# A change to a kernel

A Trainium2 kernel in Tile. Each change is traced through the code before it is run; then its result is given, and at the end why.

## The inputs

From the reference program:

~~~python
D_MODEL = 2048
BATCH = 1
SEQ = 256
DEPTH = 2
CHUNK = 64
EPS = 1e-6
D_POOL = D_MODEL // 2
POOL_WINDOWS = (2, 4, 8, 16)
N_POOL_GROUPS = len(POOL_WINDOWS)
POOL_GROUP = D_POOL // N_POOL_GROUPS
D_CONV = D_MODEL // 2
CONV_K = 31
D_AB_IN = D_POOL + 2 * D_CONV
D_SHORT = D_MODEL
SHORT_K = 3
D_FF = 4 * D_MODEL
N_EVEN = (DEPTH + 1) // 2
N_ODD = DEPTH // 2
kernel_name = "hybrid_pool_conformer_shortconv_trunk"
_drawn_inputs = setup_inputs
def setup_inputs(seed: int = 0) -> dict:
    key = jax.random.key(seed)
    ks = jax.random.split(key, 20)
    f32 = jnp.float32
    def nrm(k, shape, scale):
        return jax.random.normal(k, shape, f32) * scale
    def gain(k, shape):
        return 1.0 + 0.02 * jax.random.normal(k, shape, f32)
    return {
        "x": jax.random.normal(ks[0], (BATCH, SEQ, D_MODEL), f32),
        "mix_pre_g": gain(ks[1], (DEPTH, D_MODEL)),
        "mix_post_g": gain(ks[2], (DEPTH, D_MODEL)),
        "ffn_pre_g": gain(ks[3], (DEPTH, D_MODEL)),
        "ffn_post_g": gain(ks[4], (DEPTH, D_MODEL)),
        "ab_w_in": nrm(ks[5], (N_EVEN, D_MODEL, D_AB_IN), D_MODEL ** -0.5),
        "pool_w": nrm(ks[6], (N_EVEN, N_POOL_GROUPS, POOL_GROUP, POOL_GROUP), POOL_GROUP ** -0.5),
        "pool_scale": 1.0 + 0.1 * jax.random.normal(ks[7], (N_EVEN, D_POOL), f32),
        "conv_w": nrm(ks[8], (N_EVEN, CONV_K, D_CONV), CONV_K ** -0.5),
        "conv_b": nrm(ks[9], (N_EVEN, D_CONV), 0.02),
        "conv_ln_g": gain(ks[10], (N_EVEN, D_CONV)),
        "conv_ln_b": nrm(ks[11], (N_EVEN, D_CONV), 0.02),
        "ab_w_out": nrm(ks[12], (N_EVEN, D_POOL + D_CONV, D_MODEL), (D_POOL + D_CONV) ** -0.5),
        "sc_w_in": nrm(ks[13], (N_ODD, D_MODEL, 3 * D_SHORT), D_MODEL ** -0.5),
        "sc_conv_w": nrm(ks[14], (N_ODD, SHORT_K, D_SHORT), SHORT_K ** -0.5),
        "sc_w_out": nrm(ks[15], (N_ODD, D_SHORT, D_MODEL), D_SHORT ** -0.5),
        "ffn_w1": nrm(ks[16], (DEPTH, D_MODEL, D_FF), D_MODEL ** -0.5),
        "ffn_w2": nrm(ks[17], (DEPTH, D_FF, D_MODEL), D_FF ** -0.5),
    }
def setup_inputs(seed=0):
    import zlib
    import numpy as np
    out = dict(_drawn_inputs(seed))
    spreads = {}
    factors = {'ffn_pre_g': 2.874,
     'ffn_post_g': 3.341,
     'conv_ln_g': 14.47,
     'conv_ln_b': 14.358,
     'mix_post_g': 2.958,
     'pool_scale': 5.002}
    for name, (base, spread) in spreads.items():
        noise = np.random.default_rng([zlib.crc32(name.encode()), seed]).standard_normal(out[name].shape)
        drawn = base * np.exp(spread * noise) if base else spread * noise
        out[name] = __import__('jax').numpy.asarray(drawn.astype(out[name].dtype))
    for name, factor in factors.items():
        out[name] = (out[name] * factor).astype(out[name].dtype)
    return out
~~~

## The kernel

This version passes the check below.

~~~python
from contextlib import ExitStack
import numpy as np
import concourse.bass as bass
import concourse.tile as tile
from concourse import mybir
from concourse.masks import make_identity
from concourse._compat import with_exitstack
F32 = mybir.dt.float32
F32R = mybir.dt.float32r
BF16 = mybir.dt.bfloat16
AF = mybir.ActivationFunctionType
ALU = mybir.AluOpType
P = 128
D = 2048
T = 256
NT = T // P
KT = D // P
CB = 512
NCB = D // CB
DFF = 4 * D
DP = D // 2
PG = DP // 4
CONV_K = 31
HALO = CONV_K - 1
WINDOWS = (2, 4, 8, 16)
EPS = 1e-6
@with_exitstack
def trunk_kernel(
    ctx: ExitStack,
    tc: tile.TileContext,
    x, mix_pre_g, mix_post_g, ffn_pre_g, ffn_post_g, ab_w_in, pool_w, pool_scale,
    conv_w, conv_b, conv_ln_g, conv_ln_b, ab_w_out, sc_w_in, sc_conv_w, sc_w_out,
    ffn_w1, ffn_w2, pool_win, inv_cnt, out,
):
    nc = tc.nc
    pe, act, dve, pool = nc.tensor, nc.scalar, nc.vector, nc.gpsimd
    cst = ctx.enter_context(tc.tile_pool(name="cst", bufs=1))
    wp = ctx.enter_context(tc.tile_pool(name="wp", bufs=9))
    xp = ctx.enter_context(tc.tile_pool(name="xp", bufs=4))
    ap_ = ctx.enter_context(tc.tile_pool(name="ap", bufs=3))
    mp = ctx.enter_context(tc.tile_pool(name="mp", bufs=2))
    tp = ctx.enter_context(tc.tile_pool(name="tp", bufs=6))
    sp = ctx.enter_context(tc.tile_pool(name="sp", bufs=8))
    ps_g = ctx.enter_context(tc.tile_pool(name="ps_g", bufs=4, space=bass.MemoryType.PSUM))
    ps_t = ctx.enter_context(tc.tile_pool(name="ps_t", bufs=2, space=bass.MemoryType.PSUM))
    ps_c = ctx.enter_context(tc.tile_pool(name="ps_c", bufs=2, space=bass.MemoryType.PSUM))
    uid = [0]
    def nm(s):
        uid[0] += 1
        return f"{s}_{uid[0]}"
    def t512(shape=(P, CB), dt=F32):
        return tp.tile(list(shape), dt, tag="t512", name=nm("t"))
    def small(n=1):
        return sp.tile([P, n], F32, tag="sm", name=nm("sm"), padded_shape=[P, 4])
    def psg():
        return ps_g.tile([P, CB], F32, tag="g", name=nm("pg"))
    def pst():
        return ps_t.tile([P, CB], F32, tag="t", name=nm("pt"))
    xs = [cst.tile([P, D], F32, tag=f"x{t}", name=f"x{t}") for t in range(NT)]
    def load_x(t, c):
        cs = slice(c * CB, (c + 1) * CB)
        nc.sync.dma_start(xs[t][:, cs], x[t * P : (t + 1) * P, cs])
    ident = cst.tile([P, P], F32, tag="ident", name="ident")
    make_identity(nc, ident)
    ones = cst.tile([P, P], F32, tag="ones", name="ones")
    pool.memset(ones, 1.0 / DP)
    eps_t = cst.tile([P, 1], F32, tag="eps", name="eps_t")
    pool.memset(eps_t, EPS)
    par = cst.tile([P, 96 + 48 + 248], F32, tag="par", name="par")
    offs = {}
    def par_load(keyed, col, eng=pool):
        rows = t512()[:, :P]
        n = 0
        for key, v in keyed:
            offs.setdefault(key, col + n)
            eng.dma_start(rows[n : n + v.shape[0], :], v)
            n += v.shape[0]
        def tr():
            p = pst()
            pe.transpose(p[:, :n], rows[:n, :], ident[:n, :n])
            act.copy(par[:, col : col + n], p[:, :n])
        return tr
    def chan_rows(src):
        return src.rearrange("l (k p) -> (l k) p", p=P)
    def pcol(key, i):
        o = offs[key] + i
        return par[:, o : o + 1]
    specs = []
    def add_seg(w, k0, nk, c0):
        ids = []
        for k in range(k0, k0 + nk, 2):
            specs.append(
                (w[k * P : (k + 2) * P, c0 : c0 + CB].rearrange("(j p) n -> p j n", p=P), 2)
            )
            ids.append(len(specs) - 1)
        return ids
    seg = {}
    w0 = ab_w_in[0]
    for key, c0 in (("v0", DP), ("g0", 2 * DP), ("v1", DP + CB), ("g1", 2 * DP + CB),
                    ("u0", 0), ("u1", CB)):
        seg[key] = add_seg(w0, 0, KT, c0)
    seg["pw"] = []
    for h in range(2):
        specs.append((pool_w[0, 2 * h : 2 * h + 2].rearrange("g (c p) e -> p (g c) e", p=P), 4))
        seg["pw"].append(len(specs) - 1)
    for h in range(2):
        for cb in range(2):
            seg.setdefault(f"o{cb}a", []).extend(add_seg(ab_w_out[0], 4 * h, 4, cb * CB))
    for cb in (2, 3):
        seg[f"o{cb}a"] = add_seg(ab_w_out[0], 0, 8, cb * CB)
    for cb in (2, 3, 0, 1):
        seg[f"o{cb}b"] = add_seg(ab_w_out[0], 8, 8, cb * CB)
    NE = 8
    def add_ffn(l):
        for e in range(NE):
            for c in range(2):
                seg[f"f1_{l}_{e}_{c}"] = add_seg(ffn_w1[l], 0, KT, (2 * e + c) * CB)
            for cb in range(NCB):
                seg[f"f2_{l}_{e}_{cb}"] = add_seg(ffn_w2[l], 8 * e, 8, cb * CB)
    add_ffn(0)
    for j in range(4):
        for key, c0 in (("C", D), ("u", 2 * D), ("B", 0)):
            seg[f"s{key}{j}"] = add_seg(sc_w_in[0], 0, KT, c0 + j * CB)
    for cb in range(NCB):
        seg[f"so{cb}"] = add_seg(sc_w_out[0], 0, KT, cb * CB)
    add_ffn(1)
    pool_lo = set()
    for key in ("f1_0_0_0", "sC0", "f1_1_0_0"):
        pool_lo |= set(range(seg[key][0], seg[key][0] + 9))
    wt = {}
    nxt = [0]
    lo_eng = [lambda i: dve]
    def prep_to(i):
        while nxt[0] <= min(i, len(specs) - 1):
            src, nj = specs[nxt[0]]
            raw = wp.tile([P, 2 * CB], F32, tag="raw", name=nm("raw"), bufs=4)
            nc.sync.dma_start(raw.rearrange("p (j n) -> p j n", j=nj), src)
            hi = wp.tile([P, 2 * CB], F32R, tag="whi", name=nm("whi"))
            lo = wp.tile([P, 2 * CB], F32R, tag="wlo", name=nm("wlo"))
            act.copy(hi, raw)
            (pool if nxt[0] in pool_lo else lo_eng[0](nxt[0])).tensor_tensor(lo, raw, hi.bitcast(F32), ALU.subtract)
            wt[nxt[0]] = (hi, lo)
            nxt[0] += 1
    AHEAD = 8
    bg = []
    def run_bg(n=7):
        while bg and n > 0:
            bg.pop(0)()
            n -= 1
    tasks = []
    def later(d, fn):
        tasks.append([d, fn])
    def tick():
        run_bg()
        for task in tasks:
            task[0] -= 1
        while True:
            due = [task for task in tasks if task[0] <= 0]
            if not due:
                break
            tasks.remove(due[0])
            due[0][1]()
    def mms(ps, lhs, ids, k0, start, stop):
        prep_to(ids[-1])
        n = 2 * len(ids)
        for i, c in enumerate(ids):
            if i and i % 2 == 0:
                tick()
            hi, lo = wt[c]
            for j in range(2):
                k = 2 * i + j
                lh, ll = lhs(k0 + k)
                wh = hi[:, j * CB : (j + 1) * CB]
                wl = lo[:, j * CB : (j + 1) * CB]
                pe.matmul(ps, lh, wh, start=start and k == 0, stop=False)
                pe.matmul(ps, lh, wl, start=False, stop=False)
                pe.matmul(ps, ll, wh, start=False, stop=stop and k == n - 1)
        tick()
    def ahead(ids, t):
        n = len(ids)
        prep_to(ids[-1] + (AHEAD // 2 if t == 0 else AHEAD))
    def split_cols(p, col0, dst, scale_cols):
        hi, lo = dst
        for j in range(4):
            pj = p[:, j * P : (j + 1) * P]
            act.activation(hi[:, col0 + j, :], pj, AF.Copy, scale=scale_cols[j])
        for j in range(4):
            pj = p[:, j * P : (j + 1) * P]
            dve.scalar_tensor_tensor(
                lo[:, col0 + j, :], pj, scale_cols[j], hi[:, col0 + j, :].bitcast(F32),
                ALU.mult, ALU.subtract,
            )
    def split_plain(src, hi, lo):
        act.copy(hi, src)
        dve.tensor_tensor(lo, src, hi.bitcast(F32), ALU.subtract)
    def transpose4(src, p):
        for j in range(4):
            pe.transpose(p[:, j * P : (j + 1) * P], src[:, j * P : (j + 1) * P], ident)
    xT = {}
    def new_xT(t):
        for h in range(2):
            xT[t, h] = (
                xp.tile([P, 8, P], F32R, tag="xh", name=nm("xh")),
                xp.tile([P, 8, P], F32R, tag="xl", name=nm("xl")),
            )
    def lhs_x(t):
        def f(k):
            hi, lo = xT[t, k // 8]
            return hi[:, k % 8, :], lo[:, k % 8, :]
        return f
    def norm_chunk(t, c, gkey, gbase):
        p = pst()
        transpose4(xs[t][:, c * CB : (c + 1) * CB], p)
        split_cols(p, 4 * (c % 2), xT[t, c // 2], [pcol(gkey, gbase + 4 * c + j) for j in range(4)])
    def sumsq(parts):
        s = small()
        dve.tensor_reduce(s, parts, mybir.AxisListType.X, ALU.add)
        return s
    def row_ssq(t):
        parts = small(4)
        for c in range(4):
            junk = tp.tile([P, CB], BF16, tag="junk", name=nm("junk"), bufs=2)
            act.activation(junk, xs[t][:, c * CB : (c + 1) * CB], AF.Square,
                           accum_out=parts[:, c : c + 1])
        v = small()
        dve.tensor_scalar(v, sumsq(parts), 1.0 / D, EPS, ALU.mult, ALU.add)
        return v
    def rsqrt(v, y=None, root=None):
        s = small()
        if root:
            root(s)
        else:
            act.activation(s, v, AF.Sqrt)
        y = y or small()
        dve.reciprocal(y, s)
        h = small()
        dve.scalar_tensor_tensor(h, y, v, y, ALU.mult, ALU.mult)
        dve.tensor_scalar(h, h, -0.5, 1.5, ALU.mult, ALU.add)
        dve.tensor_tensor(y, y, h, ALU.mult)
        return y
    ms, rr, nparts = {}, {}, {}
    def row_scale(t):
        rr[t] = sp.tile([P, 1], F32, tag="rr", name=nm("rr"), bufs=4)
        rsqrt(row_ssq(t), rr[t])
    def post_gain(src, l, cb):
        g = mp.tile([P, CB], F32, tag="gp", name=nm("gp"))
        nc.sync.dma_start(g, src[l, cb * CB : (cb + 1) * CB].partition_broadcast(P))
        return g
    def close_row(t, s, nxt_gain, final=False):
        if not final:
            new_xT(t)
        for c in range(4):
            cs = slice(c * CB, (c + 1) * CB)
            if final and c == 0:
                for q in (slice(0, CB // 2), slice(CB // 2, CB)):
                    dve.scalar_tensor_tensor(xs[t][:, q], ms[t][:, q], s, xs[t][:, q],
                                             ALU.mult, ALU.add)
                    nc.sync.dma_start(out[t * P : (t + 1) * P, q], xs[t][:, q])
                continue
            dve.scalar_tensor_tensor(xs[t][:, cs], ms[t][:, cs], s, xs[t][:, cs], ALU.mult, ALU.add)
            if final:
                nc.sync.dma_start(out[t * P : (t + 1) * P, cs], xs[t][:, cs])
            else:
                later(2 + (c + 1) // 2, lambda c=c: norm_chunk(t, c, *nxt_gain))
    for t in range(NT):
        new_xT(t)
    first = par_load((("mix_pre", chan_rows(mix_pre_g)),), 0, act)
    ps_v = [psg(), psg()]
    def first_mm(t, i):
        lhs = lhs_x(t)
        hi, lo = wt[seg["v0"][i]]
        for k in (2 * i, 2 * i + 1):
            lh, ll = lhs(k)
            sl = slice((k % 2) * CB, (k % 2 + 1) * CB)
            pe.matmul(ps_v[t], lh, hi[:, sl], start=k == 0, stop=False)
            pe.matmul(ps_v[t], lh, lo[:, sl], start=False, stop=False)
            pe.matmul(ps_v[t], ll, hi[:, sl], start=False, stop=k == KT - 1)
    def first_norm(t, c):
        norm_chunk(t, c, "mix_pre", 0)
    first()
    for c in range(NCB):
        load_x(0, c)
        if c == 0:
            prep_to(0)
        load_x(1, c)
        first_norm(0, c)
        first_norm(1, c)
        for i in (2 * c, 2 * c + 1):
            prep_to(i)
            for t in range(NT):
                first_mm(t, i)
    rest = [
        par_load((("ffn_pre", chan_rows(ffn_pre_g)), ("conv_b", chan_rows(conv_b)),
                  ("ln_g", chan_rows(conv_ln_g)), ("ln_b", chan_rows(conv_ln_b)),
                  ("pool_scale", chan_rows(pool_scale))), 32),
        par_load((("scw", chan_rows(sc_conv_w[0])),), 96),
        par_load((("cw", chan_rows(conv_w[0])[:124]),), 144),
        par_load((("cw2", chan_rows(conv_w[0])[124:]),), 268),
    ]
    for t in range(NT):
        row_scale(t)
    for i, tr in enumerate(rest):
        later(1 + i, tr)
    pp = mp.tile([P, 8, HALO + T], F32, tag="m", name="pp")
    pool.memset(pp[:, :, :HALO], 0.0)
    cs_ = mp.tile([P, 8, T], F32, tag="m", name="cs_")
    def conv_half(h):
        accs = [ps_c.tile([P, 2, T], F32, tag="c", name=nm("acc")) for _ in range(2)]
        for k in range(CONV_K):
            for i in range(4):
                def op(k=k, i=i):
                    ct = 4 * h + i
                    a = accs[i // 2][:, i % 2, :]
                    src = pp[:, ct, k : k + T]
                    wcol = pcol("cw", k * 8 + ct)
                    if k == 0:
                        dve.tensor_scalar(a, src, wcol, pcol("conv_b", ct), ALU.mult, ALU.add)
                    else:
                        dve.scalar_tensor_tensor(a, src, wcol, a, ALU.mult, ALU.add)
                bg.append(op)
        for i in range(2):
            bg.append(lambda i=i: act.copy(cs_[:, 4 * h + 2 * i : 4 * h + 2 * i + 2, :], accs[i]))
    def gate_t(h, t, gl):
        p = pst()
        transpose4(gl, p)
        act.copy(
            pp[:, 4 * h : 4 * h + 4, HALO + t * P : HALO + (t + 1) * P],
            p.rearrange("p (c n) -> p c n", c=4),
        )
        if t == NT - 1:
            conv_half(h)
    uh, ul = {}, {}
    yT = {}
    pd_, pwin, icnt = {}, [], {}
    def load_pool():
        for s in range(2):
            raw = wp.tile([P, 2 * CB], F32, tag="raw", name=nm("rw"), bufs=4)
            nc.sync.dma_start(raw, pool_win[:, s * 1024 : (s + 1) * 1024])
            w = ap_.tile([P, 2 * CB], F32R, tag="ah" if s == 0 else "al", name=nm("pwin"))
            act.copy(w, raw)
            pwin.append(w)
    def pool_sum(g):
        ic = t512((P, T))
        nc.sync.dma_start(ic, inv_cnt[g * T : (g + 1) * T].partition_broadcast(P))
        p = pst()
        for c in range(2):
            ct = 2 * g + c
            o = p[:, c * T : (c + 1) * T]
            n = 0
            for s in range(2):
                for m in (uh[s], ul[s]):
                    pe.matmul(o, m[:, ct * P : (ct + 1) * P], pwin[s][:, g * T : (g + 1) * T],
                              start=n == 0, stop=n == 3)
                    n += 1
        pd = t512((P, 2, T))
        dve.tensor_tensor(
            pd, p.rearrange("p (c n) -> p c n", c=2),
            ic.unsqueeze(1).to_broadcast([P, 2, T]), ALU.mult,
        )
        ph = tp.tile([P, 2, T], F32R, tag="ph", name=nm("ph"), bufs=2)
        pl = tp.tile([P, 2, T], F32R, tag="pl", name=nm("pl"), bufs=2)
        split_plain(pd, ph, pl)
        pd_[g] = (ph, pl)
    def new_yT(i):
        yT[i] = (
            xp.tile([P, 4, T], F32R, tag="xh", name=nm("yh")),
            xp.tile([P, 4, T], F32R, tag="xl", name=nm("yl")),
        )
    def pool_mix(g):
        ph, pl = pd_[g]
        wh, wl = wt[seg["pw"][g // 2]]
        if g % 2 == 0:
            new_yT(g // 2)
        yh, yl = yT[g // 2]
        q = pst()
        for e in range(2):
            o = q[:, e * T : (e + 1) * T]
            n = 0
            for c in range(2):
                base = ((g % 2) * 2 + c) * 256 + e * P
                sh, sl_ = wh[:, base : base + P], wl[:, base : base + P]
                for a, b in ((sh, ph), (sl_, ph), (sh, pl)):
                    pe.matmul(o, a, b[:, c, :], start=n == 0, stop=n == 5)
                    n += 1
            kt = 2 * g + e
            sc = pcol("pool_scale", kt)
            act.activation(yh[:, kt % 4, :], o, AF.Copy, scale=sc)
            dve.scalar_tensor_tensor(yl[:, kt % 4, :], o, sc, yh[:, kt % 4, :].bitcast(F32),
                                     ALU.mult, ALU.subtract)
    vps = {}
    for t in range(NT):
        vps[t] = ps_v[t]
    for key in ("g0", "v1", "g1", "u0", "u1"):
        h = int(key[1])
        ids = seg[key]
        if key == "g0":
            lo_eng[0] = lambda i: pool
        if key == "u0":
            load_pool()
        for t in range(NT):
            ahead(ids, t)
            ps = psg()
            mms(ps, lhs_x(t), ids, 0, True, True)
            if key[0] == "v":
                vps[t] = ps
            elif key[0] == "g":
                sg = t512()
                act.activation(sg, ps, AF.Sigmoid, scale=rr[t])
                gl = t512()
                dve.scalar_tensor_tensor(gl, vps[t], rr[t], sg, ALU.mult, ALU.mult)
                later(1, lambda h=h, t=t, gl=gl: gate_t(h, t, gl))
            else:
                if h == 0:
                    uh[t] = ap_.tile([P, DP], F32R, tag="ah", name=nm("uh"))
                    ul[t] = ap_.tile([P, DP], F32R, tag="al", name=nm("ul"))
                sl = slice(h * CB, (h + 1) * CB)
                act.activation(uh[t][:, sl], ps, AF.Copy, scale=rr[t])
                dve.scalar_tensor_tensor(
                    ul[t][:, sl], ps, rr[t], uh[t][:, sl].bitcast(F32), ALU.mult, ALU.subtract
                )
        if key[0] == "u":
            prep_to(seg["pw"][-1])
            for i in range(2):
                later(1 + i, lambda g=2 * h + i: pool_sum(g))
                later(3 + i, lambda g=2 * h + i: pool_mix(g))
    def lhs_y(t):
        def f(k):
            hi, lo = yT[k // 4]
            return hi[:, k % 4, t * P : (t + 1) * P], lo[:, k % 4, t * P : (t + 1) * P]
        return f
    def ln_stats(t):
        xc = cs_[:, :, t * P : (t + 1) * P]
        mean = pst()[:, :P]
        for ct in range(8):
            pe.matmul(mean, ones, xc[:, ct, :], start=ct == 0, stop=ct == 7)
        dve.tensor_tensor(xc, xc, mean.unsqueeze(1).to_broadcast([P, 8, P]), ALU.subtract)
        sqs = []
        for h in range(2):
            sq = t512((P, 4, P))
            act.activation(sq, xc[:, 4 * h : 4 * h + 4, :], AF.Square)
            sqs.append(sq)
        later(1, lambda: ln_apply(t, xc, sqs))
    def ln_apply(t, xc, sqs):
        tsl = slice(t * P, (t + 1) * P)
        var = pst()[:, :P]
        for ct in range(8):
            pe.matmul(var, ones, sqs[ct // 4][:, ct % 4, :], start=ct == 0, stop=ct == 7)
        v = t512((P, P))
        dve.tensor_scalar(v, var, EPS, None, ALU.add)
        s = t512((P, P))
        act.activation(s, v, AF.Sqrt)
        y = t512((P, P))
        dve.reciprocal(y, s)
        dve.tensor_tensor(v, v, y, ALU.mult)
        dve.tensor_tensor(v, v, y, ALU.mult)
        dve.tensor_scalar(v, v, -0.5, 1.5, ALU.mult, ALU.add)
        dve.tensor_tensor(y, y, v, ALU.mult)
        dve.tensor_tensor(xc, xc, y.unsqueeze(1).to_broadcast([P, 8, P]), ALU.mult)
        for h in range(2):
            z = t512((P, 4, P))
            for i in range(4):
                ct = 4 * h + i
                dve.tensor_scalar(z[:, i, :], xc[:, ct, :], pcol("ln_g", ct), pcol("ln_b", ct),
                                  ALU.mult, ALU.add)
            sg = t512((P, 4, P))
            act.activation(sg, z, AF.Sigmoid)
            if t == NT - 1 and h == 1:
                warm = small()
                act.activation(warm, sg[:, 0, 0:1], AF.Sqrt)
            dve.tensor_tensor(z, z, sg, ALU.mult)
            hi, lo = yT[2 + h]
            split_plain(z, hi[:, :, tsl], lo[:, :, tsl])
    def mix_evac(t, cb, ps, gp, parts):
        junk = tp.tile([P, CB], BF16, tag="junk", name=nm("junk"), bufs=2)
        i = nparts[t] = nparts.get(t, -1) + 1
        act.activation(junk, ps, AF.Square, accum_out=parts[t][:, i % 4 : i % 4 + 1])
        dve.tensor_tensor(ms[t][:, cb * CB : (cb + 1) * CB], ps, gp, ALU.mult)
    def mix_close(t, parts, nxt_gain, final=False):
        base = small()
        dve.tensor_scalar(base, sumsq(parts[t][:, :3]), 1.0 / D, EPS, ALU.mult, ALU.add)
        last = parts[t][:, 3:4]
        v = small()
        dve.scalar_tensor_tensor(v, last, 1.0 / D, base, ALU.mult, ALU.add)
        r = rsqrt(v, root=lambda s: act.activation(s, last, AF.Sqrt, bias=base, scale=1.0 / D))
        close_row(t, r, nxt_gain, final)
    pss = {}
    for h in range(2):
        for cb in range(2):
            ids = seg[f"o{cb}a"][2 * h : 2 * h + 2]
            for t in range(NT):
                prep_to(ids[-1] + 4)
                if h == 0:
                    pss[cb, t] = psg()
                mms(pss[cb, t], lhs_y(t), ids, 4 * h, h == 0, h == 1)
    part = {}
    for t in range(NT):
        part[t] = ap_.tile([P, 2 * CB], F32, tag="ah", name=nm("opart"))
        for cb in range(2):
            act.copy(part[t][:, cb * CB : (cb + 1) * CB], pss[cb, t])
    for cb in (2, 3):
        ids = seg[f"o{cb}a"]
        for t in range(NT):
            prep_to(ids[-1] + 4)
            pss[cb, t] = psg()
            if (cb, t) == (2, 0):
                run_bg(10**6)
                for h in range(2):
                    new_yT(2 + h)
                for i in range(NT):
                    later(1 + i, lambda i=i: ln_stats(i))
            mms(pss[cb, t], lhs_y(t), ids, 0, True, False)
    parts = {t: sp.tile([P, 4], F32, tag="pt", name=nm("parts"), bufs=4) for t in range(NT)}
    lo_eng[0] = lambda i: dve
    for t in range(NT):
        ms[t] = mp.tile([P, D], F32, tag="m", name=nm("m"))
    gps = {}
    for cb, t in ((2, 0), (2, 1), (3, 0), (3, 1), (0, 0), (1, 0), (0, 1), (1, 1)):
        ids = seg[f"o{cb}b"]
        if cb not in gps:
            gps[cb] = post_gain(mix_post_g, 0, cb)
        ahead(ids, t)
        if cb >= 2:
            ps = pss[cb, t]
            mms(ps, lhs_y(t), ids, 8, False, True)
        else:
            ps = psg()
            mms(ps, lhs_y(t), ids, 8, True, True)
            o = part[t][:, cb * CB : (cb + 1) * CB]
            dve.tensor_tensor(o, ps, o, ALU.add)
            ps = o
        mix_evac(t, cb, ps, gps[cb], parts)
        if cb == 1:
            mix_close(t, parts, ("ffn_pre", 0))
    def ffn(l, nxt_gain, final=False):
        for t in range(NT):
            later(3 + t, lambda t=t: row_scale(t))
        parts = {t: sp.tile([P, 4], F32, tag="pt", name=nm("parts"), bufs=4) for t in range(NT)}
        for t in range(NT):
            ms[t] = mp.tile([P, D], F32, tag="m", name=nm("m"))
        for e in range(NE):
            aT = {t: (ap_.tile([P, 8, P], F32R, tag="ah", name=nm("ah")),
                      ap_.tile([P, 8, P], F32R, tag="al", name=nm("al"))) for t in range(NT)}
            for c in range(2):
                ids = seg[f"f1_{l}_{e}_{c}"]
                for t in range(NT):
                    ahead(ids, t)
                    ps = psg()
                    mms(ps, lhs_x(t), ids, 0, True, True)
                    rl = t512()
                    act.activation(rl, ps, AF.Relu, scale=rr[t])
                    a = t512()
                    act.activation(a, rl, AF.Square)
                    def tr(a=a, dst=aT[t], sl=slice(4 * c, 4 * c + 4)):
                        p = pst()
                        transpose4(a, p)
                        split_plain(p.rearrange("p (c n) -> p c n", c=4),
                                    dst[0][:, sl, :], dst[1][:, sl, :])
                    later(1, tr)
            def lhs_a(t):
                hi, lo = aT[t]
                return lambda k: (hi[:, k, :], lo[:, k, :])
            last = e == NE - 1
            order = [(cb, t) for cb in range(NCB) for t in range(NT)]
            if last:
                order = [(0, 0), (1, 0), (0, 1), (1, 1), (2, 0), (3, 0), (2, 1), (3, 1)]
            gps = {}
            for cb, t in order:
                ids = seg[f"f2_{l}_{e}_{cb}"]
                ahead(ids, t)
                ps = psg()
                mms(ps, lhs_a(t), ids, 0, True, True)
                dst = ms[t][:, cb * CB : (cb + 1) * CB]
                if e == 0:
                    act.copy(dst, ps)
                    continue
                dve.tensor_tensor(dst, ps, dst, ALU.add)
                if last:
                    if cb not in gps:
                        gps[cb] = post_gain(ffn_post_g, l, cb)
                    junk = tp.tile([P, CB], BF16, tag="junk", name=nm("junk"), bufs=2)
                    act.activation(junk, dst, AF.Square, accum_out=parts[t][:, cb : cb + 1])
                    eng = pool if final and (cb, t) == (NCB - 1, NT - 1) else dve
                    eng.tensor_tensor(dst, dst, gps[cb], ALU.mult)
                    if cb == NCB - 1:
                        mix_close(t, parts, nxt_gain, final)
    ffn(0, ("mix_pre", KT))
    for t in range(NT):
        later(3 + t, lambda t=t: row_scale(t))
    def sc_pad(j, t, pr, pad, cv):
        p = pst()
        transpose4(pr, p)
        act.copy(pad[:, :, 2 + t * P : 2 + (t + 1) * P], p.rearrange("p (c n) -> p c n", c=4))
        if t < NT - 1:
            return
        for k in range(3):
            for i in range(4):
                wcol = pcol("scw", k * 16 + 4 * j + i)
                if k == 0:
                    dve.tensor_scalar(cv[:, i, :], pad[:, i, :T], wcol, None, ALU.mult)
                else:
                    dve.scalar_tensor_tensor(cv[:, i, :], pad[:, i, k : k + T], wcol,
                                             cv[:, i, :], ALU.mult, ALU.add)
    def sc_gate(j, t, bs, cv):
        p = pst()
        transpose4(bs, p)
        tsl = slice(t * P, (t + 1) * P)
        yv = t512((P, 4, P))
        dve.tensor_tensor(yv, p.rearrange("p (c n) -> p c n", c=4), cv[:, :, tsl], ALU.mult)
        split_plain(yv, yT[j][0][:, :, tsl], yT[j][1][:, :, tsl])
    for j in range(4):
        cg = {}
        pj = mp.tile([P, 2, 4, 2 + T], F32, tag="m", name=nm("pj"))
        pad, cv = pj[:, 0], pj[:, 1, :, :T]
        pool.memset(pad[:, :, :2], 0.0)
        yT[j] = (
            (ap_ if j < 3 else xp).tile([P, 4, T], F32R, tag="ah" if j < 3 else "xh", name=nm("yh")),
            (ap_ if j < 3 else xp).tile([P, 4, T], F32R, tag="al" if j < 3 else "xl", name=nm("yl")),
        )
        for key in ("C", "u", "B"):
            ids = seg[f"s{key}{j}"]
            for t in range(NT):
                ahead(ids, t)
                ps = psg()
                mms(ps, lhs_x(t), ids, 0, True, True)
                if key == "C":
                    cg[t] = t512()
                    act.activation(cg[t], ps, AF.Copy, scale=rr[t])
                elif key == "u":
                    pr = t512()
                    dve.scalar_tensor_tensor(pr, ps, rr[t], cg[t], ALU.mult, ALU.mult)
                    later(1, lambda j=j, t=t, pr=pr, pad=pad, cv=cv: sc_pad(j, t, pr, pad, cv))
                else:
                    bs = t512()
                    act.activation(bs, ps, AF.Copy, scale=rr[t])
                    later(1, lambda j=j, t=t, bs=bs, cv=cv: sc_gate(j, t, bs, cv))
    parts = {t: sp.tile([P, 4], F32, tag="pt", name=nm("parts"), bufs=4) for t in range(NT)}
    for t in range(NT):
        ms[t] = mp.tile([P, D], F32, tag="m", name=nm("m"))
    for cb in range(NCB):
        ids = seg[f"so{cb}"]
        gp = post_gain(mix_post_g, 1, cb)
        for t in range(NT):
            ahead(ids, t)
            ps = psg()
            mms(ps, lhs_y(t), ids, 0, True, True)
            mix_evac(t, cb, ps, gp, parts)
            if cb == NCB - 1:
                mix_close(t, parts, ("ffn_pre", KT))
    ffn(1, None, final=True)
def _constants():
    win = np.zeros((P, 2, 4, T), np.float32)
    inv = np.zeros((4, T), np.float32)
    for g, w in enumerate(WINDOWS):
        for t in range(T):
            cnt = min(t + 1, w)
            inv[g, t] = np.float32(1.0) / np.float32(cnt)
            for s in range(t - cnt + 1, t + 1):
                win[s % P, s // P, g, t] += 1.0
            win[t % P, t // P, g, t] -= cnt
    return win.reshape(P, -1), inv.reshape(-1)
_INS = ["x", "mix_pre_g", "mix_post_g", "ffn_pre_g", "ffn_post_g", "ab_w_in", "pool_w",
        "pool_scale", "conv_w", "conv_b", "conv_ln_g", "conv_ln_b", "ab_w_out", "sc_w_in",
        "sc_conv_w", "sc_w_out", "ffn_w1", "ffn_w2"]
def kernel(**inputs):
    import concourse.bacc as _bacc
    from concourse.bass_utils import run_bass_kernel_spmd as _run
    nc = _bacc.Bacc("TRN2", target_bir_lowering=False, num_devices=1)
    arrays, args = {}, []
    for name in _INS:
        a = np.ascontiguousarray(inputs[name])
        if name == "x":
            a = a.reshape(T, D)
        arrays[f"in_{name}_dram"] = a
        args.append(nc.dram_tensor(f"in_{name}_dram", a.shape, mybir.dt.from_np(a.dtype),
                                   kind="ExternalInput").ap())
    for name, a in zip(("pool_win", "inv_cnt"), _constants()):
        arrays[f"in_{name}_dram"] = a
        args.append(nc.dram_tensor(f"in_{name}_dram", a.shape, mybir.dt.from_np(a.dtype),
                                   kind="ExternalInput").ap())
    args.append(nc.dram_tensor("out_0_dram", (T, D), F32, kind="ExternalOutput").ap())
    with tile.TileContext(nc, schedule_with_timeline_sim=True) as tc:
        trunk_kernel(tc, *args)
    r = _run(nc, [arrays], core_ids=[0])
    return r.results[0]["out_0_dram"].reshape(1, T, D)
~~~

## The check

Each version is built for the chip and then run in the instruction-level simulator with its race detector on. The run must end, and the outputs must be finite and agree with the reference within bounds. A version can fail by a data race, a semaphore race, a deadlock, NaN or inf, wrong values, a read of memory that it has not written, or a refusal by the build. The simulator fills memory that was never written with NaN and refuses most reads of bytes that still belong to an earlier tile. Tile gives a tile its slot at its first write; tiles of one tag take their slots in the order in which the code first writes them, while other ready work may be reordered; a deadlock over slots is found when the kernel is built. The race detector takes semaphore waits and drains, with what follows from them, as order. Queue order serves between TensorE's matmuls and transposes, except in the row-tile case below; on another engine it does not order a compute instruction's write after an earlier compute instruction's read, whatever the distance. It also counts as data races, when nothing orders them, two engines on one PSUM bank and 32-partition quadrant, reads included; two matmuls from different row tiles of one tiling mode into one bank and quadrant; and two Pool instructions in which different Q7 cores both read or both write the same 16 partitions, the cores being counted from each operand's start partition. A wait on an engine's compute instruction covers its earlier compute instructions. Most reads of SBUF or PSUM bytes last written under another tensor's name are refused, padding included.

## Change 1, to the kernel above

~~~diff
--- before.py
+++ after.py
@@ -126,7 +126,7 @@
     add_ffn(1)
     pool_lo = set()
     for key in ("f1_0_0_0", "sC0", "f1_1_0_0"):
-        pool_lo |= set(range(seg[key][0], seg[key][0] + 9))
+        pool_lo |= set()
     wt = {}
     nxt = [0]
     lo_eng = [lambda i: dve]
@@ -138,10 +138,16 @@
             hi = wp.tile([P, 2 * CB], F32R, tag="whi", name=nm("whi"))
             lo = wp.tile([P, 2 * CB], F32R, tag="wlo", name=nm("wlo"))
             act.copy(hi, raw)
-            (pool if nxt[0] in pool_lo else lo_eng[0](nxt[0])).tensor_tensor(lo, raw, hi.bitcast(F32), ALU.subtract)
-            wt[nxt[0]] = (hi, lo)
+            i_, on_pool = nxt[0], nxt[0] in pool_lo
+            def low(raw=raw, hi=hi, lo=lo, on_pool=on_pool, eng=lo_eng[0](i_)):
+                for s in ((slice(0, CB), slice(CB, 2 * CB)) if on_pool else (slice(None),)):
+                    (pool if on_pool else eng).tensor_tensor(
+                        lo[:, s], raw[:, s], hi.bitcast(F32)[:, s], ALU.subtract)
+            low()
+            wt[i_] = (hi, lo)
             nxt[0] += 1
     AHEAD = 8
+    URGENT = 150
     bg = []
     def run_bg(n=7):
         while bg and n > 0:
@@ -175,6 +181,27 @@
                 pe.matmul(ps, lh, wh, start=start and k == 0, stop=False)
                 pe.matmul(ps, lh, wl, start=False, stop=False)
                 pe.matmul(ps, ll, wh, start=False, stop=stop and k == n - 1)
+        tick()
+    def mms_wide(ps, lhs, ids):
+        n = 2 * len(ids)
+        prep_to(ids[-1])
+        for i, c in enumerate(ids):
+            if i == n // 4:
+                tick()
+            for j in range(2):
+                k = 2 * i + j
+                wh = wt[c][0][:, j * CB : (j + 1) * CB]
+                lh, ll = lhs(k)
+                pe.matmul(ps, lh, wh, start=k == 0, stop=False)
+                pe.matmul(ps, ll, wh, start=False, stop=False)
+        tick()
+        for i, c in enumerate(ids):
+            if i == n // 4:
+                tick()
+            for j in range(2):
+                k = 2 * i + j
+                pe.matmul(ps, lhs(k)[0], wt[c][1][:, j * CB : (j + 1) * CB],
+                          start=False, stop=k == n - 1)
         tick()
     def ahead(ids, t):
         n = len(ids)
@@ -234,11 +261,14 @@
         y = y or small()
         dve.reciprocal(y, s)
         h = small()
-        dve.scalar_tensor_tensor(h, y, v, y, ALU.mult, ALU.mult)
+        dve.tensor_scalar(h, y, v, y, ALU.mult, ALU.mult)
         dve.tensor_scalar(h, h, -0.5, 1.5, ALU.mult, ALU.add)
-        dve.tensor_tensor(y, y, h, ALU.mult)
+        dve.tensor_scalar(y, y, h, None, ALU.mult)
         return y
     ms, rr, nparts = {}, {}, {}
+    def urgent(fn, *args):
+        with tc.high_priority(URGENT):
+            fn(*args)
     def row_scale(t):
         rr[t] = sp.tile([P, 1], F32, tag="rr", name=nm("rr"), bufs=4)
         rsqrt(row_ssq(t), rr[t])
@@ -261,7 +291,7 @@
             if final:
                 nc.sync.dma_start(out[t * P : (t + 1) * P, cs], xs[t][:, cs])
             else:
-                later(2 + (c + 1) // 2, lambda c=c: norm_chunk(t, c, *nxt_gain))
+                later(2 + (c + 1) // 2, lambda c=c: urgent(norm_chunk, t, c, *nxt_gain))
     for t in range(NT):
         new_xT(t)
     first = par_load((("mix_pre", chan_rows(mix_pre_g)),), 0, act)
@@ -480,7 +510,7 @@
         dve.tensor_scalar(base, sumsq(parts[t][:, :3]), 1.0 / D, EPS, ALU.mult, ALU.add)
         last = parts[t][:, 3:4]
         v = small()
-        dve.scalar_tensor_tensor(v, last, 1.0 / D, base, ALU.mult, ALU.add)
+        dve.tensor_scalar(v, last, 1.0 / D, base, ALU.mult, ALU.add)
         r = rsqrt(v, root=lambda s: act.activation(s, last, AF.Sqrt, bias=base, scale=1.0 / D))
         close_row(t, r, nxt_gain, final)
     pss = {}
@@ -528,9 +558,15 @@
             o = part[t][:, cb * CB : (cb + 1) * CB]
             dve.tensor_tensor(o, ps, o, ALU.add)
             ps = o
-        mix_evac(t, cb, ps, gps[cb], parts)
+        urgent(mix_evac, t, cb, ps, gps[cb], parts)
         if cb == 1:
-            mix_close(t, parts, ("ffn_pre", 0))
+            urgent(mix_close, t, parts, ("ffn_pre", 0))
+    def last_evac(t, cb, ps, gp, parts):
+        dst = ms[t][:, cb * CB : (cb + 1) * CB]
+        dve.tensor_tensor(ps, ps, dst, ALU.add)
+        junk = tp.tile([P, CB], BF16, tag="junk", name=nm("junk"), bufs=2)
+        act.activation(junk, ps, AF.Square, accum_out=parts[t][:, cb : cb + 1])
+        dve.tensor_tensor(dst, ps, gp, ALU.mult)
     def ffn(l, nxt_gain, final=False):
         for t in range(NT):
             later(3 + t, lambda t=t: row_scale(t))
@@ -545,7 +581,10 @@
                 for t in range(NT):
                     ahead(ids, t)
                     ps = psg()
-                    mms(ps, lhs_x(t), ids, 0, True, True)
+                    if (e, c, t) == (0, 0, 0):
+                        mms_wide(ps, lhs_x(t), ids)
+                    else:
+                        mms(ps, lhs_x(t), ids, 0, True, True)
                     rl = t512()
                     act.activation(rl, ps, AF.Relu, scale=rr[t])
                     a = t512()
@@ -573,16 +612,14 @@
                 if e == 0:
                     act.copy(dst, ps)
                     continue
-                dve.tensor_tensor(dst, ps, dst, ALU.add)
-                if last:
-                    if cb not in gps:
-                        gps[cb] = post_gain(ffn_post_g, l, cb)
-                    junk = tp.tile([P, CB], BF16, tag="junk", name=nm("junk"), bufs=2)
-                    act.activation(junk, dst, AF.Square, accum_out=parts[t][:, cb : cb + 1])
-                    eng = pool if final and (cb, t) == (NCB - 1, NT - 1) else dve
-                    eng.tensor_tensor(dst, dst, gps[cb], ALU.mult)
-                    if cb == NCB - 1:
-                        mix_close(t, parts, nxt_gain, final)
+                if not last:
+                    dve.tensor_tensor(dst, ps, dst, ALU.add)
+                    continue
+                if cb not in gps:
+                    gps[cb] = post_gain(ffn_post_g, l, cb)
+                urgent(last_evac, t, cb, ps, gps[cb], parts)
+                if cb == NCB - 1:
+                    urgent(mix_close, t, parts, nxt_gain, final)
     ffn(0, ("mix_pre", KT))
     for t in range(NT):
         later(3 + t, lambda t=t: row_scale(t))
@@ -621,7 +658,10 @@
             for t in range(NT):
                 ahead(ids, t)
                 ps = psg()
-                mms(ps, lhs_x(t), ids, 0, True, True)
+                if (j, key, t) == (0, "C", 0):
+                    mms_wide(ps, lhs_x(t), ids)
+                else:
+                    mms(ps, lhs_x(t), ids, 0, True, True)
                 if key == "C":
                     cg[t] = t512()
                     act.activation(cg[t], ps, AF.Copy, scale=rr[t])
@@ -643,9 +683,9 @@
             ahead(ids, t)
             ps = psg()
             mms(ps, lhs_y(t), ids, 0, True, True)
-            mix_evac(t, cb, ps, gp, parts)
+            urgent(mix_evac, t, cb, ps, gp, parts)
             if cb == NCB - 1:
-                mix_close(t, parts, ("ffn_pre", KT))
+                urgent(mix_close, t, parts, ("ffn_pre", KT))
     ffn(1, None, final=True)
 def _constants():
     win = np.zeros((P, 2, 4, T), np.float32)
~~~

### Trace

1. Hunks in order.
- `pool_lo |= set()`: the set stays empty.
- `prep_to`: the `lo` subtract moves into `low()`, called at once; tags raw, whi, wlo. `URGENT = 150`.
- `mms_wide`: new matmul order into one `psg()` tile, with its own `tick()` count, which moves the firing of `later` tasks.
- `rsqrt`: two ops become `tensor_scalar` on tags sm and, from `row_scale`, rr.
- `urgent`: wraps a call in `tc.high_priority`.
- `close_row`: `norm_chunk` deferred under `urgent`.
- `mix_close`: `v` by `tensor_scalar`.
- Layer-0 mix: evac and close under `urgent`.
- `last_evac`: VectorE writes into `ps` (tag g); touches junk, parts, ms.
- `ffn`: `mms_wide` at `(0, 0, 0)`; last `e` uses `last_evac`; the Pool multiply goes.
- Short-conv loop: `mms_wide` at `(0, "C", 0)`.
- Layer-1 mix under `urgent`.

2. `low()`. `on_pool` is always false, so one full-width subtract runs on `lo_eng[0](i_)`, evaluated when `low` is defined inside that trip. The specs that were in `pool_lo` go to `lo_eng`, which is `dve` from `lo_eng[0] = lambda i: dve` onward. Operands are all SBUF, `wt[i_]` is the same pair. Values unchanged.

3. Scalar rewrites. `tensor_scalar(h, y, v, y, mult, mult)` is y·v·y with two fp32 [P,1] pointer scalars of one dtype. `tensor_scalar(y, y, h, None, mult)` is y·h. `tensor_scalar(v, last, 1/D, base, mult, add)` is last/D + base. Every caller passes [P,1] tiles. The read of `h` as a pointer right after its write is a same-engine read after write on a pool tile, which Tile tracks. Same arithmetic.

4. Accumulation in `mms_wide`. With 8 ids, n = 16. Pass one issues hi·hi and lo·hi for k = 0..15 with `start=k == 0` on the first only; pass two issues hi·lo with `stop` at k = 15. All 48 products of `mms` are there. Tasks fired by the ticks write `pst()` banks, not this one. The group holds 8 whi and 8 wlo slots, as `mms` across t = 0 and t = 1 already needs, against `bufs=9`.

5. Tick count. `mms` with 8 ids ticks before i = 2, 4, 6 and at the end: 4. `mms_wide` ticks before i = 4 (`n // 4`), after pass one, before i = 4 of pass two, and at the end: also 4, at other places. The question is whether a read of `xT` now precedes its deferred write.

6. Tasks at entry to `ffn(0)`. The order ends (0,0), (1,0), (0,1), (1,1). `mix_close(0)` follows (1,0) and queues `norm_chunk(0, c)` with delays 2 + (c+1)//2 = 2, 3, 3, 4. Each `o{cb}b` segment has 4 ids, so `mms` ticks twice (before i = 2, end). (0,1) and (1,1) give 4 ticks, so all four chunks of t = 0 are traced before `ffn` starts. `mms_wide(ps, lhs_x(0), ids)` reads a fully written `xT[0, *]`.

7. t = 1. `mix_close(1)` queues delays 2, 3, 3, 4; `ffn` queues `row_scale(0)` at 3 and `row_scale(1)` at 4. The four ticks of `mms_wide` fire chunk 0 at tick 2, chunks 1, 2 and `row_scale(0)` at tick 3, chunk 3 and `row_scale(1)` at tick 4. `act.activation(rl, ps, Relu, scale=rr[t])` comes after the call, so `rr[0]` is the new one, and t = 1 finds `xT[1, *]` complete.

8. The other two entries. At the end of `ffn(0)` the order is ..., (3,0), (2,1), (3,1): `mix_close(0)` after (3,0), then two `mms` of 4 ids, 4 ticks, so t = 0 is closed before `(0, "C", 0)`. Entry to `ffn(1)` differs: the `so` loop runs cb = 3, t = 0, then t = 1 with 8 ids, 4 ticks; chunks 0..3 of t = 0 fire at ticks 2, 3, 3, 4. Complete again. `sc_gate` tasks from j = 3 are unaffected, since that call is plain `mms`.

9. xh/xl slots (`bufs=4`). Could later firing deadlock? At entry to `ffn(0)`, `xT[1, 0]` is first written at tick 2, now after pass one instead of before i = 4. Its slot belongs to a tile (a yT of the mix) whose readers were all traced earlier. No slot depends on the current group finishing. The `norm_chunk` transposes are traced later than before relative to the matmuls, never earlier than their inputs.

10. `last_evac`. `dve.tensor_tensor(ps, ps, dst, ALU.add)` has one PSUM input, one SBUF input and an fp32 in-place PSUM output. The Trainium skill, "PSUM — Partial Sum Buffer", allows VectorE at most one tensor input from PSUM and 4-byte writes; both hold. `dst` was written at e = 0 by `act.copy(dst, ps)` and summed through e = 6. The sum equals the old `dst`; its square goes to `parts[t][:, cb]`, and `dst = ps·gp` matches the old product.

11. Bank conflict? ScalarE's Square reads `ps`, then VectorE reads `ps`: two engines on one bank, reads included. Both accesses are on one PSUM tile, whose same-bank pairs across engines Tile serializes, so the multiply carries a wait on the Square, and the Square a wait on the add. The same page says VectorE writes leave the written-bits alone; the next user of the slot opens with `start=True` and overwrites all 512 columns.

12. Gains, tag gp, `bufs=2`. Last-`e` order: gps[0] at (0,0), gps[1] at (1,0); gps[2] at (2,0) needs gps[0] released after (0,1), gps[3] needs (1,1) done. Both precede. The load now comes before the add rather than after it, which adds no new dependency. With the Pool multiply gone, its waits go too; `close_row` reads `ms[t]` after a VectorE write of the same tile.

13. `urgent`. `tc.high_priority` is not defined in the printed code; its effect beyond reordering ready work is not given. Under priority, tags junk, sm, t, xh and xl are still first written in code order, and data edges come from tile accesses. `mix_close` takes `base`, the `sumsq` result, `v`, `s`, `y`, `h`: 6 sm tiles of 8 slots, as before. An urgent `norm_chunk` taking a `pst()` slot cannot jump an earlier tile of tag t. `nparts` is now advanced only by `mix_evac`, as before: 4 per t per mix, so `i % 4` runs 0..3 twice. No pool grows.

14. Weighing. No certain fault is found. The possible ones are a build refusal over the signature of `tc.high_priority(URGENT)` or the two-pointer `tensor_scalar`, and a slot cycle under the new priorities; neither follows from the printed lines. The riskiest new access is `mms_wide` reading `lhs_x(0)` for k up to 7 before its first tick, closed by `later(2 + (c + 1) // 2, ...)` whose four ticks have all elapsed at each of the three entries. The forecast is a pass.

Verdict before the run: it passes the check (chance of passing: 82 in 100).

### Result

The version passed the check. It also gave the right result on a Trainium2 chip.

## Why change 1 passed

A near version deadlocked:

~~~text
DeadlockException: Deadlock detected!
Tile raw_435_2409 (needed by I-2410, InstDMACopy from kernel.py::138) is waiting for a slot of tag 'raw' of pool 'wp' (bufs=4); all of that tag's slots are held by raw_408_2296, raw_411_2301, raw_414_2306, raw_417_2311.
Tile gp_1461_7667 (needed by I-7668, InstDMACopy from kernel.py::279) is waiting for a slot of tag 'gp' of pool 'mp' (bufs=2); all of that tag's slots are held by gp_1427_7499, gp_1442_7554.
If the tiles on a line above must be live at the same time, raise bufs= for their tag or give some of them another tag.
  line 718, in kernel: with tile.TileContext(nc, schedule_with_timeline_sim=True) as tc:
~~~

From that version to this one (the hunks that bear on the fault; 5 others are left out):

~~~diff
--- before.py
+++ after.py
@@ -125,9 +125,8 @@
         seg[f"so{cb}"] = add_seg(sc_w_out[0], 0, KT, cb * CB)
     add_ffn(1)
-    pool_lo, lazy_lo = set(), set()
+    pool_lo = set()
     for key in ("f1_0_0_0", "sC0", "f1_1_0_0"):
-        lazy_lo |= set(seg[key])
+        pool_lo |= set()
     wt = {}
-    pending = {}
     nxt = [0]
     lo_eng = [lambda i: dve]
@@ -145,11 +144,9 @@
                     (pool if on_pool else eng).tensor_tensor(
                         lo[:, s], raw[:, s], hi.bitcast(F32)[:, s], ALU.subtract)
-            if i_ in lazy_lo and not on_pool:
-                pending[i_] = low
-            else:
-                low()
+            low()
             wt[i_] = (hi, lo)
             nxt[0] += 1
     AHEAD = 8
+    URGENT = 150
     bg = []
     def run_bg(n=7):
@@ -202,6 +199,4 @@
             if i == n // 4:
                 tick()
-            if c in pending:
-                pending.pop(c)()
             for j in range(2):
                 k = 2 * i + j
~~~

The place that the near version's message names first is tag `raw` (`bufs=4`), which feeds 8-spec segments. A `raw` tile is freed only after both its readers, `act.copy(hi, raw)` and the `lo` subtract. Here `low()` follows the copy in the same `prep_to` trip, so each slot frees without waiting on any later load.

The near version stored `pending[i_] = low` for all 8 specs of `f1_0_0_0` and called it in pass two of `mms_wide`. Counting `nm()` names, `raw_408`, `411`, `414` and `417` are that segment's first four specs, loaded by `ahead` at (1, 0). `raw_435`, loaded at (1, 1), is the fifth, and the message shows it waiting on those four.

The message does not print the whole cycle. Likely, `ahead(ids, 0)` in `ffn` traces `low()` for four specs of `f1_0_0_1` before pass two. Tile first writes `wlo` tiles in code order, so the deferred subtracts queue behind these, and these need `raw` tiles behind `raw_435`. The `gp` line is likely a consequence: readers of `gp_1427` and `gp_1442` lie downstream.

The deciding rule, that a slot is held until its tile's last reader, is Tile's, as is the write order that closes the cycle; the message shows only which tiles hold the slots. The `raw` tile line with `bufs=4` also stands in the passing kernel, protected by the immediate `low()`.

The trace in hindsight. Steps 5 to 8 (4 ticks against delays 2, 3, 3, 4) and 10 to 11 decided it; their counts hold. Step 1 noted `low()` "called at once", but no step counted the 4 `raw` slots against 8 specs, where the near version deadlocked. Step 9, "traced later than before", is false for chunk 3: tick 4 follows all 48 matmuls in both orders; ticks 2 and 3 move from 24 to 32 and from 36 to 40. Step 13 rested on the unprinted `tc.high_priority`. The build and the chip run settle step 14's doubts: that call, the two-pointer `tensor_scalar`, and a slot cycle under priorities.

To carry over. When a change wraps or defers the last reader of a pooled tile, count how many tiles of that tag are loaded before the reader is traced and compare with `bufs`. Check also whether later tiles of the reader's output tag are first written ahead of it.
